# A change to a kernel

A Trainium2 kernel in raw Bass. Each change is traced through the code before it is run; then its result is given, and at the end why.

## The inputs

From the reference program:

~~~python
D_MODEL = 1024
BATCH = 1
SEQ = 256
DEPTH = 2
DEC_BATCH = 8
DEC_SEQ = 1
PAST_LEN = 2048
PAGE_SIZE = 128
N_EVEN = (DEPTH + 1) // 2
N_ODD = DEPTH // 2
MIX_A = D_MODEL // 2
MIX_B = D_MODEL - MIX_A
HG_HEAD_DIM = 128
HG_HEADS = MIX_A // HG_HEAD_DIM
GDN_HEAD_DIM = 128
GDN_HEADS = MIX_B // GDN_HEAD_DIM
GDN_CONV = 4
POOL_WINDOWS = (2, 4, 8, 16)
POOL_GROUPS = len(POOL_WINDOWS)
POOL_GROUP_DIM = D_MODEL // POOL_GROUPS
POOL_BUF = max(POOL_WINDOWS) - 1
D_FF = ((8 * D_MODEL // 3 + 127) // 128) * 128
IN_EVEN = 4 * MIX_A + 4 * MIX_B + 2 * GDN_HEADS
HG_CHUNK = 32
GDN_CHUNK = 64
EPS = 1e-6
kernel_name = 'hybrid_hgrn2_gdn_pool_decoder_step'
~~~

The reference program's inputs, by name, type and shape:

~~~text
x_prompt: float32 [1, 256, 1024]
x_sample: float32 [8, 1, 1024]
state_hgrn: float32 [1, 8, 4, 128, 128]
state_gdn: float32 [1, 8, 4, 128, 128]
state_gdn_conv: float32 [1, 8, 3, 1536]
state_pool: float32 [1, 8, 15, 1024]
hgrn_lb: float32 [1, 512]
w_in_even: float32 [1, 1024, 4104]
hgrn_norm_w: float32 [1, 128]
gdn_conv_w: float32 [1, 4, 1536]
gdn_a_log: float32 [1, 4]
gdn_dt_bias: float32 [1, 4]
gdn_norm_w: float32 [1, 128]
w_out_even: float32 [1, 1024, 1024]
pool_w_in: float32 [1, 1024, 1024]
pool_w_group: float32 [1, 4, 256, 256]
pool_scale: float32 [1, 1024]
norm_ffn1: float32 [2, 1024]
ffn1_w_gate: float32 [2, 1024, 2816]
ffn1_w_up: float32 [2, 1024, 2816]
ffn1_w_down: float32 [2, 2816, 1024]
norm_mix: float32 [2, 1024]
norm_ffn2: float32 [2, 1024]
ffn2_w_gate: float32 [2, 1024, 2816]
ffn2_w_up: float32 [2, 1024, 2816]
ffn2_w_down: float32 [2, 2816, 1024]
final_norm: float32 [1024]
~~~

## The kernel

This version passes the check below. Parts that the changes do not touch are left out, as marked.

~~~python
from contextlib import ExitStack
import numpy as np
import concourse.bass as bass
from concourse import mybir
F32 = mybir.dt.float32
F32R = mybir.dt.float32r
BF16 = mybir.dt.bfloat16
U16 = mybir.dt.uint16
ALU = mybir.AluOpType
ACT = mybir.ActivationFunctionType
P = 128
EPS = 1e-6
PROMPT, NSAMP = 256, 8
TOK = PROMPT + NSAMP
CH = PROMPT // P
D, DFF = 1024, 2816
KD, KF = D // P, DFF // P
BLK = 256
NB = DFF // BLK
HEADS, DH = 4, 128
MIX = D // 2
CONV = 4
CT = 3 * MIX // P
HALF = TOK // 2
WINDOWS = (2, 4, 8, 16)
PBUF = max(WINDOWS) - 1
PAD = PBUF + 1
# ... lines 28 to 32 left out
READ = {1: 4, 2: 5, 4: 6, 5: 7}
# ... lines 34 to 40 left out
S_FFN = [0, FFN_SLOTS + 40, 2 * FFN_SLOTS + 40, 3 * FFN_SLOTS + 48]
# ... lines 42 to 47 left out
def build(nc, A, O_):
    (state_hgrn, state_gdn, state_conv, state_pool, w_in, a_log, dt_bias, w_out, pool_in, pool_grp,
     f1g, f1u, f1d, f2g, f2u, f2d, x_t, params, conv_hist, w_ab) = A
    (y_prompt, y_sample, hg_p, gdn_p, conv_p, pool_p, hg_s, gdn_s, conv_s, pool_s) = O_
    FFN_W = [(f1g[0], f1u[0], f1d[0]), (f2g[0], f2u[0], f2d[0]),
             (f1g[1], f1u[1], f1d[1]), (f2g[1], f2u[1], f2d[1])]
    FFN_NORM = [0, 2, 3, 5]
    ctx = ExitStack()
    with ctx:
# ... lines 57 to 63 left out
        x = sb("x", [P, KD, TOK])
        hn = sb("hn", [P, KD, TOK])
        rstd = sb("rstd", [P, TOK])
        ident = sb("ident", [P, P])
# ... lines 68 to 75 left out
        WAB = sb("WAB", [P, KD, 32])
        SEL = sb("SEL", [P, 4, NSAMP])
        ab8 = sb("ab8", [8, 8])
        with ExitStack() as ffn_space:
            x_hi = sb("x_hi", [P, KD, TOK], F32R, ffn_space)
            x_lo = sb("x_lo", [P, KD, TOK], F32R, ffn_space)
            a_hi = sb("a_hi", [P, KF, TOK], F32R, ffn_space)
# ... lines 83 to 85 left out
        XH = sb("XH", [P, KD * TOK])
        XL = sb("XL", [P, KD * TOK])
        HS1, HS2 = XL[:, 0:512], XL[:, 512:1024]
        PT = sb("PT", [P, 32, TOK])
        C = sb("C", [P, CT, TOK])
        O = sb("O", [P, KD, TOK])
        DEC = sb("DEC", [P, 8, P])
        AT = sb("AT", [P, 8, P])
        with ExitStack() as xw_space:
            xw_hi = sb("xw_hi", [P, KD, TOK], F32R, xw_space)
            xw_lo = sb("xw_lo", [P, KD, TOK], F32R, xw_space)
# ... lines 97 to 103 stand in the diff
        VT = XVK[:, 8:16, :]
        KT = XVK[:, 16:24, :]
        VN = sb("VN", [P, 8, P])
        KTf = KT.rearrange("p i n -> p (i n)")
        QK4 = KTf[:, 128:256].rearrange("p (h bh bl m) -> p h bh bl m", h=4, bh=2, bl=4)
        READS = KTf[:, 256:768]
        HQ4 = KTf[:, 768:896].rearrange("p (y z bh bl m) -> p y z bh bl m", y=2, z=2, bh=2, bl=4)
        HREADS = (KTf[:, 896:1024], KTf[:, 0:128])
        QE = sb("QE", [P, 4, P])
        S1 = sb("S1", [P, 4, P])
        S2 = sb("S2", [P, 4, P])
        PTf = PT[:, :, :].rearrange("p a b -> p (a b)")
        QP, KS = PTf[:, 16 * TOK:16 * TOK + 1024], PTf[:, 16 * TOK + 1024:16 * TOK + 2048]
        ATT = PTf[:, 16 * TOK + 2048:16 * TOK + 3072].rearrange("p (i n) -> p i n", n=P)
        hnf = hn[:, :, :].rearrange("p a b -> p (a b)")
        QG, TOTS = hnf[:, 0:1024], hnf[:, 1024:2048]
        HVT = PTf[:, 0:1024].rearrange("p (i n) -> p i n", n=P)
        HKT = PTf[:, 1024:2048].rearrange("p (i n) -> p i n", n=P)
        GG = sb("GG", [P, 4, TOK])
        SBUFS = sb("SBUFS", [P, 2, NSAMP, P])
# ... lines 124 to 139 left out
        KM = sb("KM", [96, HEADS, P], F32R)
        VM = sb("VM", [96, NSAMP, P], F32R)
        fold = sb("fold", [P, 32])
        headm = sb("headm", [96, HEADS])
        diagm = sb("diagm", [96, NSAMP])
        WV = sb("WV", [P, 5, 32])
        CB = sb("CB", [P, CT, 24])
# ... lines 147 to 149 left out
        rsam = sb("rsam", [P, NSAMP])
        GB = XVK[0:8, :, :].rearrange("p i n -> p (i n)")[:, 0:8 * TOK].rearrange("p (a t) -> p a t", a=8)
        PBUFR = SBUFS[:, :, :, :].rearrange("p a b n -> p (a b n)")
        ps = ctx.enter_context(nc.psum_tensor("ps", [P, 8, 512], F32))
# ... lines 154 to 159 left out
        (hi_done, lo_done, used, silu_done, prod_done, ahi_done, alo_done, res_done,
         x_done, sq_done, ss_done, root_done, rstd_done, xwhi_done, xwlo_done,
         gate_done, sg_done, p_ready, const_done,
         pooled, dve_chain, act_chain, pool_chain) = [sem(n) for n in (
             "hi_done", "lo_done", "used", "silu_done", "prod_done", "ahi_done",
             "alo_done", "res_done", "x_done", "sq_done", "ss_done", "root_done", "rstd_done",
             "xwhi_done", "xwlo_done", "gate_done", "sg_done", "p_ready", "const_done", "pooled", "dve_chain",
             "act_chain", "pool_chain")]
        stage_sem = {}
        def st(name):
# ... lines 170 to 176 stand in the diff
            return (DEC, AT)[half][:, :, :].rearrange("p a b -> p (a b)").rearrange("p (a n) -> p a n", n=256)
        def tile_of(n, z):
            return ORDER5[z] if n == 5 else z
        def parts(n):
            return (x_hi, x_lo) if n == 1 else (xw_hi, xw_lo)
        def sum_bank(n):
            return SUMB[n]
        def v(base, i, per):
            return base if i is None else base + i * per
        def samples_stored(eng, bufs=range(6)):
# ... lines 187 to 199 left out
        def conv_acc(c):
            return (DEC, AT, VN)[c // 4][:, :, :].rearrange("p a b -> p (a b)")[:, c % 4 * PROMPT:(c % 4 + 1) * PROMPT]
        def conv_sums(g, c):
            return (DEC, AT, VN)[g][:, :, :].rearrange("p a b -> p (a b)").rearrange("p (k t) -> p k t", k=4)[:, :, span(c)]
# ... lines 204 to 210 left out
        def _(sp):
# ... lines 212 to 256 left out
            for c in range(CH):
                for half in range(2):
                    sp.wait_ge(st(f"y_ok{half}"), c + 1)
                    cols_y = slice(half * 512, (half + 1) * 512)
                    sp.dma_start(y_prompt[0, c * P:(c + 1) * P, cols_y], PTf[:, c * D + half * 512:c * D + half * 512 + 512])\
                        .then_inc(st("y_out"), 16)
            sp.wait_ge(st("y_ok1"), 3)
            sp.dma_start(y_sample[:, :], PTf[:, 2 * D:2 * D + KD * NSAMP]).then_inc(st("y_out"), 16)
            sp.wait_ge(st("y_out"), 16 * 5)
        def even_scalar(act, tick, link, norm, root):
# ... lines 267 to 270 left out
            def tap0(c0):
                act.wait_ge(p_ready, c0 // 2 + 2 if c0 == 8 else (2 if c0 == 4 else 4))
                for c in range(c0, c0 + 4):
                    w = C_CONV + (CONV - 1) * CT + c
                    ins = A.activation(conv_acc(c), PT[:, 16 + c, 0:PROMPT], ACT.Identity, scale=par[:, w:w + 1])
# ... lines 276 to 292 left out
            act.wait_ge(st("conv"), 1)
# ... lines 294 to 299 left out
            A.copy(SMALL[:, 0:32], ps[:, 6, 0:32]).then_inc(st("gb_tok"), 1)
# ... lines 301 to 305 left out
            A.copy(SMALL[:, 128:160], ps[:, 7, 32:64]).then_inc(st("bs"), 1)
# ... lines 307 to 318 left out
            act.wait_ge(st("conv"), 2)
# ... lines 320 to 322 left out
            def decay_state(j):
                act.wait_ge(st(f"samp_in{j if j < 6 else j - 6}"), 16 if j < 6 else 32)
                h = j % 4
                for b in range(NSAMP):
                    col = SMALL[:, 96 + 8 * h + b:97 + 8 * h + b] if j < 4 else GG[:, h, PROMPT + b:PROMPT + b + 1]
                    ins = A.activation(SV(j)[:, b, :], SV(j)[:, b, :], ACT.Identity, scale=col)
                ins.then_inc(st("samp_dec"), 1)
            act.wait_ge(st("bs"), 1)
            for j in range(4):
                decay_state(j)
# ... lines 333 to 339 stand in the diff
            A.activation(GG[:, :, :], fa, ACT.Sigmoid).then_inc(st("hg_g"), 1)
            A.activation(ksv, fa[:, :, 0:PROMPT], ACT.Sigmoid, scale=-1.0)
            A.activation(SMALL[:, 192:224].rearrange("p (h b) -> p h b", h=4), fa[:, :, PROMPT:TOK],
                         ACT.Sigmoid, scale=-1.0)
            slots(26, 27)
            act.wait_ge(st("tiles_T"), 1)
            A.copy(VT[:, :, :], psB).then_inc(st("tiles_copied"), 1)
            slots(27, 28)
            A.activation(qpv, qa[:, :, 0:PROMPT], ACT.Silu)
            A.activation(SMALL[:, 224:256].rearrange("p (h b) -> p h b", h=4), qa[:, :, PROMPT:TOK],
# ... lines 350 to 352 left out
            A.copy(READS, ps[:, 6, :]).then_inc(st("read_rows"), 1)
# ... lines 354 to 356 left out
            A.copy(HVT, psD).then_inc(st("tiles_copied"), 1)
            act.wait_ge(st("samp_vn"), 1)
            A.copy(KVH[:, 0, :].rearrange("p (h b) -> p h b", h=4), C[:, 4:8, PROMPT:TOK])
            A.copy(KVH[:, 1, :], WV[:, 0, :]).then_inc(st("kv_hi"), 1)
            slots(31, 32)
            gates = [lambda: A.activation(PT[:, 12:16, :], PT[:, 12:16, :], ACT.Sigmoid),
                     lambda: A.activation(PT[:, 28:32, :], PT[:, 28:32, :], ACT.Silu).then_inc(st("gates"), 1)]
            def read_rows(y):
                act.wait_ge(st("samp_read"), y + 2)
                A.copy(HREADS[y], ps[:, 7, 0:128]).then_inc(st("read_rows"), 1)
            for l in range(1, LEVELS):
# ... lines 368 to 370 left out
                A.copy(X, psX).then_inc(st("inv_xc"), 1)
                if l > 1:
                    act.wait_ge(st("inv_u"), l - 1)
                    for side, bank in ((0, psV), (1, psT)):
                        if l < LEVELS - 1:
                            ins = A.copy(tiles(UP, l, side), tiles(bank, l, side))
                        else:
                            ins = A.copy(U[:, 4 * side:4 * side + 4, :], bank)
                    ins.then_inc(st("inv"), 1)
                if l == 3:
                    act.wait_ge(p_ready, 16)
                    gates[0]()
                if l == 1:
                    act.wait_ge(st("kv3"), 1)
                    A.copy(KVH[:, 0, :], SMALL[:, 192:224])
                    A.copy(KVH[:, 1, :].rearrange("p (h b) -> p h b", h=4), PT[:, 8:12, PROMPT:TOK])\
                        .then_inc(st("kv_hi"), 1)
                if l == LEVELS - 1:
# ... lines 389 to 391 left out
                    A.activation(PT[:, 12:16, :], PT[:, 12:16, :], ACT.Identity, scale=par[:, C_HGN:C_HGN + 1])
                    A.activation(PT[:, 28:32, :], PT[:, 28:32, :], ACT.Identity, scale=par[:, C_GDN:C_GDN + 1])\
# ... lines 394 to 399 left out
            A.copy(S1[:, :, :], psA[:, 0:4, :]).then_inc(st("s1"), 1)
            act.wait_ge(st("tiles_T"), 5)
            A.copy(HKT, psC).then_inc(st("tiles_copied"), 1)
            act.wait_ge(st("hs_mm"), 1)
            A.copy(HS1, ps[:, 2, :]).then_inc(st("hs1"), 1)
# ... lines 405 to 412 left out
            A.activation(RN[:, 0:HALF], ps[:, 2, 0:HALF], ACT.Sqrt, bias=eps[:, 0:1], scale=1.0 / DH).then_inc(st("norm_root"), 1)
            samples_stored(act, (4, 5))
            def round_o(tiles):
                for k in tiles:
                    act.wait_ge(st("o_norm"), k + 1)
                    A.copy(x_hi[:, k, :], O[:, k, :]).then_inc(st("o_hi"), 1)
# ... lines 419 to 425 left out
            A.activation(RN2[:, 0:HALF], ps[:, 6, 0:HALF], ACT.Sqrt, bias=eps[:, 0:1], scale=1.0 / DH).then_inc(st("norm_root"), 1)
            round_o(range(4, KD))
# ... lines 428 to 441 left out
        def _(act):
# ... lines 443 to 447 left out
            def tick(s, i=None):
# ... lines 449 to 454 left out
                nc.scalar.copy(w_hi[:, w % SPL, :], raw[:, w % RAW, :]).then_inc(hi_done, 1)
            def square(n, z, d):
                if n:
                    act.wait_ge(x_done, 8 * (n - 1) + z + 1)
# ... lines 459 to 463 left out
            def norm(n, tiles=range(KD)):
                if tiles[0] == 0:
                    nc.scalar.activation(seed[:, :], eps[:, 0:1], ACT.Sqrt)
                for z in tiles:
# ... lines 468 to 471 left out
                    else:
                        act.wait_ge(x_done, 8 * (n - 1) + z + 1)
# ... lines 474 to 478 left out
            def ffn(n):
                s0, b0 = S_FFN[n], NB * n
# ... lines 481 to 485 left out
                def round_a(b, i=None):
                    act.wait_ge(prod_done, v(b + 1, i, 2))
                    f = 2 * (b - b0) if i is None else i * 4 + 2 * (b - b0)
                    nc.scalar.copy(a_hi[:, bass.ds(f, 2), :], pr[:, :, :]).then_inc(ahi_done, 1)
                def blk(b, i=None):
                    s = s0 + 4 * (b - b0)
                    tick(s, i)
                    if b > b0:
                        round_a(b - 1, i)
                    elif n:
                        root(FFN_NORM[n])
                    tick(s + 1, i)
# ... lines 498 to 506 stand in the diff
                with act.Fori(0, NB // 2) as i:
                    blk(b0 + 1, i)
                    blk(b0 + 2, i)
                s1 = s0 + 4 * NB
                tick(s1)
                round_a(b0 + NB - 1)
                for f in range(1, 5):
                    tick(s1 + f)
                with act.Fori(0, 2 if n < 3 else 1) as i:
# ... lines 516 to 528 left out
            for y in range(4):
                if y % 2 == 0:
                    act.wait_ge(raw_in[0] if y else st("raw_half"), 16)
                nc.scalar.copy(w_hi[:, 0, y * 256:(y + 1) * 256], raw[:, 0, y * 256:(y + 1) * 256])\
# ... lines 533 to 544 left out
            for d in range(KD):
# ... lines 546 to 556 left out
            for c in range(CH):
                act.wait_ge(st("y_T"), 2 * c + 1)
                nc.scalar.activation(PTf[:, c * D:c * D + 512], ps[:, 2 + 2 * c, :], ACT.Identity,
                                     scale=rinv[:, c:c + 1]).then_inc(st("y_ok0"), 1)
            act.wait_ge(ss_done, 8)
            nc.scalar.activation(rsam[:, :], ps[:, 6, 0:NSAMP], ACT.Sqrt, bias=eps[:, 0:1]).then_inc(root_done, 1)
        def even_vector(dve, tick, link, residual, weighted, root_inverse):
# ... lines 564 to 574 left out
            def tap(c0, j):
                back = CONV - 1 - j
                for c in range(c0, c0 + 4):
                    w = C_CONV + j * CT + c
                    acc = conv_acc(c)[:, back:PROMPT]
                    ins = V.scalar_tensor_tensor(acc, PT[:, 16 + c, 0:PROMPT - back], par[:, w:w + 1], acc, ALU.mult,
                                                 ALU.add)
                return ins
            def evac(n):
                dve.wait_ge(used, S_PROJ + 2 * n + 2)
                b, z = PROJ[n], 2 * ((n + 1) % 2)
                V.tensor_tensor(PT[:, 2 * b:2 * b + 2, :], ps[:, z:z + 2, 0:TOK], rstd2, ALU.mult)\
                    .then_inc(p_ready, 1)
# ... lines 588 to 591 left out
            V.tensor_tensor(WAB[:, :, 0:8], WAB[:, :, 0:8], par[:, 8:16].unsqueeze(2).broadcast_to([P, KD, 8]), ALU.mult)\
# ... lines 593 to 626 left out
            dve.wait_ge(p_ready, 6)
            def wall(j):
                return par[:, C_CONV + j * CT:C_CONV + (j + 1) * CT].unsqueeze(2).broadcast_to([P, CT, NSAMP])
            cs = C[:, :, PROMPT:TOK]
            hist = CB[:, :, :].rearrange("p c (b r) -> p c b r", r=CONV - 1)
            tmp = SMALL[:, 256:256 + CT * NSAMP].rearrange("p (c b) -> p c b", c=CT)
            link(V.tensor_tensor(cs, PT[:, 16:28, PROMPT:TOK], wall(CONV - 1), ALU.mult))
            for j in range(CONV - 1):
                link(V.tensor_tensor(tmp, hist[:, :, :, j], wall(j), ALU.mult))
                ins = V.tensor_tensor(cs, cs, tmp, ALU.add)
                if j < CONV - 2:
                    link(ins)
            ins.then_inc(st("conv"), 1)
            dve.wait_ge(st("conv"), 1)
            dve.wait_ge(st("gate_rows"), 2)
            dve.wait_ge(st("gate_act"), 1)
            for y in range(2):
                ins = V.tensor_tensor(SMALL[0:8, 256 + 32 * y:288 + 32 * y].rearrange("p (h b) -> p h b", h=4),
                                      GB[:, 5 + y, PROMPT:TOK].unsqueeze(1).broadcast_to([8, 4, NSAMP]),
                                      ident[0:8, 4 * y:4 * y + 4].unsqueeze(2).broadcast_to([8, 4, NSAMP]), ALU.mult)
# ... lines 647 to 654 stand in the diff
            slots(15, 16)
            evacuate(7)
            link(tap(8, 1))
            tap(8, 0).then_inc(st("conv"), 1)
            dve.wait_ge(st("gb_tok"), 1)
            tokv = SMALL[:, 0:32].rearrange("p (c y j) -> p c y j", c=2, y=2)
            beta = SMALL[:, 56:64]
            V.tensor_copy(beta.rearrange("p (c h) -> p c h", c=2), tokv[:, :, 1, 4:8])
            link(V.tensor_scalar(SMALL[:, 72:80].rearrange("p (c h) -> p c h", c=2), tokv[:, :, 1, 4:8], -1.0,
                                 None, ALU.mult))
# ... lines 665 to 733 left out
            def kv_rows(y):
# ... lines 735 to 737 left out
                V.tensor_tensor(KM[:, :, :], ps[0:96, 7, 256:384].unsqueeze(1).broadcast_to([96, HEADS, P]),
                                headm[:, :].unsqueeze(2).broadcast_to([96, HEADS, P]), ALU.mult)
                V.tensor_tensor(VM[:, :, :], ps[0:96, 7, 384:512].unsqueeze(1).broadcast_to([96, NSAMP, P]),
                                diagm[:, :].unsqueeze(2).broadcast_to([96, NSAMP, P]), ALU.mult)\
                    .then_inc(st("kv_rows"), 1)
            idb = ident[:, :].unsqueeze(1).broadcast_to([P, 8, P])
# ... lines 744 to 746 left out
                return half_cols(lvl[:, m, :].bitcast(U16), l, side).unsqueeze(1).broadcast_to([P, n, P >> (l + 1), 1 << l])
            def parts_of(bank, l):
                v = bank.rearrange("p h (c j r) -> p h c j r", c=CH, r=1 << l)
                return v[:, :, 0], v[:, :, 1]
            def merge(a, l, bank):
                c0, c1 = parts_of(bank, l)
                V.copy_predicated(tiles(a[:, 4:8, :], l, 0), halves(LEVELS + l, l, 0), c0)
                return V.copy_predicated(tiles(a[:, 0:4, :], l, 1), halves(l, l, 1), c1)
            def merge_att(l):
# ... lines 756 to 762 stand in the diff
            slots(27, 28)
            dve.wait_ge(st("gdn_in"), 1)
            for side, m in ((0, LEVELS), (1, 0)):
                ins = V.copy_predicated(tiles(UP, 1, side), halves(m, 1, side), tiles(AT[:, 0:4, :], 1, side))
            ins.then_inc(st("inv"), 1)
            slots(28, 29)
            dve.wait_ge(st("tiles_T"), 2)
            V.copy_predicated(T[:, 4:8, :], mask(LEVELS), psX)
            V.copy_predicated(T[:, 0:4, :], mask(0), psX).then_inc(st("inv_tc"), 1)
            slots(29, 30)
            dve.wait_ge(st("hg_in"), 1)
            link(V.tensor_scalar(SMALL[:, 224:256], SMALL[:, 224:256], DH ** -0.5, None, ALU.mult))
            V.tensor_tensor(WV[:, 3, :], SMALL[:, 192:224], SMALL[:, 224:256], ALU.mult).then_inc(st("samp_kq"), 1)
            link(V.scalar_tensor_tensor(QG.rearrange("p (h t) -> p h t", h=4), QP.rearrange("p (h t) -> p h t", h=4),
                                        DH ** -0.5, GG[:, :, 0:PROMPT], ALU.mult, ALU.mult))
            V.tensor_scalar(QP, QP, DH ** -0.5, None, ALU.mult).then_inc(st("hg_q"), 1)
# ... lines 779 to 820 left out
            for r in range(LEVELS + 1):
# ... lines 822 to 830 left out
                if r == LEVELS:
# ... lines 832 to 836 left out
                    V.tensor_tensor(VN[:, 0:4, :], psB[:, 0:4, :], beta[:, 0:4].unsqueeze(2).broadcast_to([P, 4, P]),
# ... lines 838 to 850 left out
                if r == 1:
                    kv_parts(1, hb(SMALL[:, 192:224]), PT[:, 8:12, smp])
# ... lines 853 to 862 left out
            link(V.tensor_tensor(hb(WV[:, 4, :]), hb(ps[:, 7, 160:192]), PT[:, 8:12, smp], ALU.mult))
# ... lines 864 to 869 left out
            link(V.tensor_tensor(VN[:, 4:8, :], psA[:, 4:8, :],
                                 SMALL[:, 52:56].unsqueeze(2).broadcast_to([P, 4, P]), ALU.mult))
            V.tensor_tensor(VT[:, 4:8, :], VT[:, 4:8, :], VN[:, 4:8, :], ALU.subtract).then_inc(st("rhs1"), 1)
# ... lines 873 to 879 left out
            V.tensor_tensor(VN[:, 4:8, :], psB[:, 0:4, :], beta[:, 4:8].unsqueeze(2).broadcast_to([P, 4, P]), ALU.mult)\
# ... lines 881 to 885 left out
            V.tensor_tensor(O[:, 0:4, 0:PROMPT], psC.rearrange("p (h c) t -> p h (c t)", h=4),
                            PT[:, 12:16, 0:PROMPT], ALU.mult)
            V.tensor_tensor(O[:, 0:4, smp], O[:, 0:4, smp], PT[:, 12:16, smp], ALU.mult).then_inc(st("o_gated"), 1)
# ... lines 889 to 914 left out
            for c in range(CH):
                V.tensor_tensor(O[:, 4:8, c * P:(c + 1) * P], psA[:, 4 * c:4 * c + 4, :], PT[:, 28:32, c * P:(c + 1) * P],
                                ALU.mult)
            V.tensor_tensor(O[:, 4:8, smp], O[:, 4:8, smp], PT[:, 28:32, smp], ALU.mult).then_inc(st("o_gated"), 1)
# ... lines 919 to 938 left out
        def odd_vector(dve, tick, link, residual, root_inverse):
            V = nc.vector
            W = PAD + TOK
            up = PTf[:, 0:KD * W].rearrange("p (k t) -> p k t", k=KD)
            wa = PTf[:, KD * W:2 * KD * W].rearrange("p (k t) -> p k t", k=KD)
            wb = PTf[:, 2 * KD * W:3 * KD * W].rearrange("p (k t) -> p k t", k=KD)
            dve.wait_ge(x_done, 8 * 4)
            tick(S_PIN)
            root_inverse(4)
            link(V.memset(up[:, :, 0:PAD], 0.0))
# ... lines 949 to 952 left out
            end = PAD + PROMPT
            for m, gi in enumerate(GROUPS):
# ... lines 955 to 957 left out
                V.tensor_tensor(up[:, pair, PAD:], ps[:, z:z + 2, 0:TOK], rstd2, ALU.mult).then_inc(st("pool_u"), 1)
                dve.wait_ge(st("pool_u"), m + 1)
                if m < 3:
                    tick(S_PIN + 2 * m + 2)
                src, dst = up, wa
# ... lines 963 to 968 left out
                win = src[:, pair, PAD:PAD + PROMPT]
                u = up[:, pair, PAD:PAD + PROMPT]
# ... lines 971 to 973 left out
                us = up[:, pair, PAD + PROMPT:]
# ... lines 975 to 985 left out
        def _(dve):
# ... lines 987 to 998 left out
            def residual(scale, ended, n=None, tiles=range(KD)):
                for z in tiles:
# ... lines 1001 to 1003 left out
                    nc.vector.scalar_tensor_tensor(x[:, d, :], ps[:, (z + 2) % 8 if n == 5 else d, 0:TOK], sc, x[:, d, :], ALU.mult, ALU.add)\
                        .then_inc(x_done, 1)
# ... lines 1006 to 1020 left out
            def ffn(n):
                s0, b0 = S_FFN[n], NB * n
                def gate(b, i=None):
                    dve.wait_ge(used, v(s0 + 4 * (b - b0) + (2 if b else 3), i, 8))
                    if b > b0:
                        dve.wait_ge(alo_done, v(b, i, 2))
                    st4 = 4 * ((b - b0 + (n == 3)) % 2)
# ... lines 1028 to 1032 left out
                def prod(b, i=None):
                    dve.wait_ge(sg_done, v(b + 1, i, 2))
                    dve.wait_ge(used, v(s0 + 4 * (b - b0) + 4, i, 8))
                    st4 = 4 * ((b - b0 + (n == 3)) % 2) + 2
                    nc.vector.tensor_tensor(pr[:, :, :], sg[:, :, :], ps[:, st4:st4 + 2, 0:TOK], ALU.mult)\
                        .then_inc(prod_done, 1)
                def lo_a(b, i=None):
                    dve.wait_ge(ahi_done, v(b + 1, i, 2))
                    f = 2 * (b - b0) if i is None else i * 4 + 2 * (b - b0)
# ... lines 1042 to 1044 left out
                def blk(b, i=None):
                    s = s0 + 4 * (b - b0)
                    if b > b0:
# ... lines 1048 to 1050 left out
                    if b > b0:
# ... lines 1052 to 1061 left out
                blk(b0)
                with dve.Fori(0, NB // 2) as i:
                    blk(b0 + 1, i)
                    blk(b0 + 2, i)
                s1 = s0 + 4 * NB
                prod(b0 + NB - 1)
                tick(s1)
                lo_a(b0 + NB - 1)
# ... lines 1070 to 1073 left out
                dve.wait_ge(alo_done, b0 + NB)
# ... lines 1075 to 1079 left out
                residual(0.5, lambda d: (res_done, 7 * n + d + 1) if d < KD - 1 else (used, s1 + KF), FFN_NORM[n] + 1)
                tick(s1 + KF - 1)
            def constants():
                dve.wait_ge(st("consts"), 1)
                link(nc.vector.tensor_tensor(fold[:, :], ident[:, 0:32], ident[:, 32:64], ALU.add))
                link(nc.vector.tensor_tensor(fold[:, :], fold[:, :], ident[:, 64:96], ALU.add))
                link(nc.vector.tensor_tensor(fold[:, :], fold[:, :], ident[:, 96:128], ALU.add))
# ... lines 1087 to 1089 left out
                for b in range(2, NSAMP):
# ... lines 1091 to 1093 left out
                    if b < NSAMP - 1:
# ... lines 1095 to 1100 left out
            nc.vector.memset(mean_w[:, :], 1.0 / D).then_inc(const_done, 1)
# ... lines 1102 to 1133 left out
            for c in range(CH):
                dve.wait_ge(st("y_T"), 2 * c + 2)
                nc.vector.tensor_scalar(PTf[:, c * D + 512:(c + 1) * D], ps[:, 3 + 2 * c, :], rinv[:, c:c + 1],
# ... lines 1137 to 1141 left out
            nc.vector.tensor_tensor(PTf[:, 2 * D:2 * D + KD * NSAMP].rearrange("p (k b) -> p k b", k=KD),
                                    XH[:, :].rearrange("p (k t) -> p k t", k=KD)[:, :, PROMPT:TOK],
                                    rsam[:, :].unsqueeze(1).broadcast_to([P, KD, NSAMP]), ALU.mult).then_inc(st("y_ok1"), 1)
        def even_tensor(pe, mm, three, blk_slot, first_slots, xw_slot):
            tr = nc.tensor.transpose
# ... lines 1147 to 1149 left out
            def slots(lo, hi):
                for q in range(lo, hi):
                    n = q // 2
                    if n >= 2 and q % 2 == 0:
                        pe.wait_ge(p_ready, n - 1)
                    blk_slot(S_PROJ + q, q % 2, 2 * ((n + 1) % 2))
            ch = [(c, h) for c in range(2) for h in range(4)]
            hc = [(h, c) for h in range(4) for c in range(2)]
            pe.wait_ge(st("wab"), 1)
            for k in range(KD):
                j = 32 * (k % 4)
                ins = mm(ps[j:j + 32, 7, 0:TOK], WAB[:, k, :], x[:, k, :], start=k < 4, stop=k > 3)
            ins.then_inc(st("gb_mm"), 1)
            slots(4, 6)
            def rows_of(g):
                return part_sel[:, 24 - 8 * g:56 - 8 * g]
            pe.wait_ge(st("consts"), 2)
# ... lines 1167 to 1180 stand in the diff
            ins.then_inc(st("tok_T"), 1)
            pe.wait_ge(st("gate_rows"), 3)
            mm(ps[:, 7, 0:64], ones[0:8, :], SMALL[0:8, 256:320], start=True, stop=True).then_inc(st("gb_rows_mm"), 1)
            slots(16, 17)
            pe.wait_ge(st("gb_tok"), 1)
            gt = SMALL[:, 0:32].rearrange("p (c y j) -> p c y j", c=2, y=2)
            for c in range(CH):
                ins = mm(ps[:, 6, 32 + 4 * c:36 + 4 * c], causal[:, c, :], gt[:, c, 0, 0:4], start=True, stop=True)
            ins.then_inc(st("cum_mm"), 1)
            for i, (c, h) in enumerate(ch):
# ... lines 1191 to 1195 left out
            for y in range(2):
                for i in range(2):
                    for h in range(4):
                        ins = mm(ps[32 * h:32 * h + 32, 7, 0:HALF], rows_of(2 * y + i),
# ... lines 1200 to 1206 left out
            for y, t0 in ((0, 4), (1, 0)):
                if y:
                    pe.wait_ge(st("qk_n"), 1)
                for h in range(4):
                    rows = slice(32 * h, 32 * h + 32)
                    for i in range(2):
                        one = 32 * h + 4 * t0 + 8 * i
                        ins = mm(ps[:, 4 + h, i * HALF:(i + 1) * HALF], ident[rows, one:one + 1].broadcast_to([32, P]),
# ... lines 1215 to 1229 left out
            for i, (c, h) in enumerate(ch):
                ins = tr(psB[:, i, :], C[:, 8 + h, c * P:(c + 1) * P], ident[:, :])
# ... lines 1232 to 1234 left out
            for i in range(8):
                ins = tr(psA[:, i, :], AT[:, i, :], ident[:, :])
# ... lines 1237 to 1241 left out
            def kv_rows(y):
# ... lines 1243 to 1245 left out
                for z in range(2):
                    ins = tr(ps[0:96, 7, 256 + 128 * z:384 + 128 * z], KV3[:, z].rearrange("p a b -> p (a b)"),
                             ident[:, :])
# ... lines 1249 to 1263 left out
            for h in range(4):
                ins = tr(ps[:, 6, h * P:(h + 1) * P], READS[:, h * P:(h + 1) * P], ident[:, :])
            ins.then_inc(st("read_T"), 1)
            slots(30, 31)
            pe.wait_ge(p_ready, 15)
            for i, (h, c) in enumerate(hc):
                ins = tr(psD[:, i, :], PT[:, 8 + h, c * P:(c + 1) * P], ident[:, :])
# ... lines 1271 to 1273 left out
            pe.wait_ge(p_ready, 16)
            def read_back(y):
                pe.wait_ge(st("read_rows"), y + 2)
                tr(ps[:, 7, 256 + y * P:256 + (y + 1) * P], HREADS[y], ident[:, :]).then_inc(st("read_T"), 1)
            for r in range(LEVELS + 1):
# ... lines 1279 to 1284 left out
                if 2 <= r < LEVELS:
                    for c, bank in ((1, psV), (0, psT)):
                        for h in range(4):
                            ins = tr(bank[:, h, :], T[:, 4 * (1 - c) + h, :], ident[:, :])
                    ins.then_inc(st("inv_u"), 1)
                if r == LEVELS:
                    pe.wait_ge(st("inv"), LEVELS)
                    for i, (c, h) in enumerate(ch):
                        ins = tr(psA[:, i, :], C[:, 4 + h, c * P:(c + 1) * P], ident[:, :])
# ... lines 1294 to 1346 left out
            for h in range(4):
                ins = mm(psA[:, h, :], KT[:, h, :], VN[:, h, :], start=True, stop=True)
# ... lines 1349 to 1351 left out
            for i in range(8):
                ins = tr(psC[:, i, :], KS[:, i * P:(i + 1) * P], ident[:, :])
# ... lines 1354 to 1377 left out
            def mean_squares(y, bank):
                pe.wait_ge(st("norm_sq"), y + 2)
                for i in range(2):
                    for h in range(4):
                        ins = mm(ps[32 * h:32 * h + 32, bank, 0:HALF], rows_of(i),
                                 hn[:, 4 * y + h, i * HALF:(i + 1) * HALF], start=i == 0, stop=i == 1)
                ins.then_inc(st("norm_ss"), 1)
            def factors(y, f):
                pe.wait_ge(st("norm_r"), y + 2)
                for h in range(4):
                    rows = slice(32 * h, 32 * h + 32)
                    for i in range(2):
                        row = 32 * h + 8 * i
                        ins = mm(ps[:, 4 * y + h, i * HALF:(i + 1) * HALF], ident[rows, row:row + 1].broadcast_to([32, P]),
# ... lines 1392 to 1395 left out
            for h in range(4):
                mm(psA[:, h, :], VN[:, h, :], DEC[:, h, :], start=True, stop=True)
            for h in range(4):
# ... lines 1399 to 1401 left out
                ins = mm(psA[:, 4 + h, :], VN[:, 4 + h, :], DEC[:, 4 + h, ::-1], start=False, stop=True)
# ... lines 1403 to 1407 left out
            for h in range(4):
                ins = mm(psB[:, 4 + h, :], KT[:, 4 + h, :], VN[:, 4 + h, :], start=True, stop=True)
            ins.then_inc(st("s2_mm"), 1)
            for q, (n, half) in enumerate(WO):
# ... lines 1412 to 1415 left out
                for k4 in range(4):
# ... lines 1417 to 1424 left out
                    for j in range(2):
                        ins = three(ps[:, 2 * n + j, 0:TOK], s, k4 * BLK + j * P, x_hi[:, k, :], x_lo[:, k, :],
                                    k == 0, k == KD - 1)
                ins.then_inc(used, 1)
        def odd_tensor(pe, mm, three, first_slots, xw_slot):
            tr = nc.tensor.transpose
            W = PAD + TOK
            up = PTf[:, 0:KD * W].rearrange("p (k t) -> p k t", k=KD)
# ... lines 1433 to 1435 left out
            for d in range(KD):
# ... lines 1437 to 1439 left out
            for q in range(2, 8):
                banks = (2 * (q // 2) + 2) % 8
                if banks == sum_bank(4) and q % 2 == 0:
                    pe.wait_ge(root_done, 5)
                    pe.wait_ge(st("hist_sums"), 1)
                elif q % 2 == 0:
                    pe.wait_ge(x_done, 8 * 3 + banks + 2)
                xw_slot(S_PIN + q, q % 2, banks)
            pe.wait_ge(st("grp_in"), 32)
            for m, g in enumerate(GROUPS):
                pe.wait_ge(st("pool_d"), m + 1)
                for j in range(2):
                    for kk in range(2):
# ... lines 1453 to 1464 stand in the diff
            def three(out, s, c0, hi, lo, first, last):
                wh = w_hi[:, s % SPL, c0:c0 + P]
                wl = w_lo[:, s % SPL, c0:c0 + P]
                mm(out, wh, hi, start=first, stop=False)
                mm(out, wh, lo, start=False, stop=False)
                return mm(out, wl, hi, start=False, stop=last)
            def blk_slot(s, half, banks, i=None, k_wait=None, hi=x_hi, lo=x_lo, order=range(KD)):
                pe.wait_ge(lo_done, v(s + 1, i, 8))
                for k in order[4 * half:4 * half + 4]:
# ... lines 1474 to 1480 left out
            def xw_slot(s, half, banks, n=None, i=None):
                order = ORDER5 if n == 5 else range(KD)
                blk_slot(s, half, banks, i, n is not None and (lambda k: (xwlo_done, 8 * n + order.index(k) + 1)),
                         *parts(n), order)
            def norm(n):
                alone = range(POOLED[n], KD)
# ... lines 1487 to 1489 left out
                pe.wait_ge(pooled, n + 1)
                mm(ps[:, sum_bank(n), 0:TOK], mean_w[:, :], hn[:, tile_of(n, 0), :], start=not alone, stop=True)\
                    .then_inc(ss_done, 1)
            def first_slots(s, banks, n):
                pe.wait_ge(x_done, 8 * (n - 1) + (4 if n == 5 else banks + 2))
# ... lines 1495 to 1509 left out
            def ffn(n):
                s0, b0, nn = S_FFN[n], NB * n, FFN_NORM[n]
                def blk(b, i=None):
                    s = s0 + 4 * (b - b0)
                    banks = 4 * ((b - b0 + (n == 3)) % 2)
                    if b == b0:
                        first_slots(s, banks, nn)
                    else:
                        xw_slot(s, 0, banks, None, i)
                        xw_slot(s + 1, 1, banks, None, i)
                    if b:
                        pe.wait_ge(prod_done, v(b, i, 2))
                    if b == b0:
                        pe.wait_ge(x_done, 8 * nn)
                    xw_slot(s + 2, 0, banks + 2, nn if b == b0 and nn == 5 else None, i)
                    xw_slot(s + 3, 1, banks + 2, nn if b == b0 and nn == 5 else None, i)
                if n:
# ... lines 1527 to 1534 stand in the diff
                s1 = s0 + 4 * NB
                def down(f, ds, i=None):
                    hi, lo = (a_hi[:, f, :], a_lo[:, f, :]) if i is None else \
                        [a[:, bass.ds(i * 8 + f, 1), :].rearrange("p a t -> p (a t)") for a in (a_hi, a_lo)]
                    for d in ds:
                        ins = three(ps[:, d, 0:TOK], s1 + f, d * P, hi, lo, f == 0, f == KF - 1)
                    return ins
                pe.wait_ge(lo_done, s1 + 2)
                pe.wait_ge(alo_done, b0 + NB - 1)
                free, last = (range(4), range(4, 8)) if n == 3 else (range(4, 8), range(4))
                down(0, free)
                down(1, free)
                pe.wait_ge(prod_done, b0 + NB)
# ... lines 1548 to 1557 left out
                pe.wait_ge(alo_done, b0 + NB)
                for d in range(KD):
                    ins = down(KF - 2, [d])
                    if d == KD - 1:
                        ins.then_inc(used, 1)
                    down(KF - 1, [d]).then_inc(res_done if d < KD - 1 else used, 1)
# ... lines 1564 to 1572 left out
            def back(c, tiles):
                for d in tiles:
                    ins = nc.tensor.transpose(ps[:, 2 + 2 * c + d // 4, d % 4 * P:(d % 4 + 1) * P],
                                              XH[:, d * TOK + c * P:d * TOK + (c + 1) * P], ident[:, :])
# ... lines 1577 to 1582 left out
            pe.wait_ge(x_done, 8 * 5 + 7)
# ... lines 1584 to 1587 left out
            pe.wait_ge(pooled, 7)
# ... lines 1589 to 1595 left out
            for z in (6, 0, 7):
                ins = mm(ps[:, 6, 0:NSAMP], mean_w[:, :], hn[:, z, PROMPT:TOK], start=z == 6, stop=z == 7)
            ins.then_inc(ss_done, 1)
        @block.gpsimd
        def _(pool):
            G = nc.gpsimd
# ... lines 1602 to 1606 left out
            link(G.memset(ident[:, :], 0.0))
            G.affine_select(out=ident[:, :], in_=ident[:, :], compare_op=ALU.not_equal, fill=1.0, base=0,
                            pattern=[[-1, P]], channel_multiplier=1).then_inc(st("consts"), 1)
            link(G.memset(ab8[:, :], 0.0))
            pool.dma_start(ab8[0:4, 0:1], dt_bias.rearrange("a h -> h a")).then_inc(st("ab_in"), 16)
            pool.dma_start(ab8[0:4, 1:2], a_log.rearrange("a h -> h a")).then_inc(st("ab_in"), 16)
            link(G.memset(WAB[:, :, :], 0.0))
            pool.dma_start(WAB[:, :, 0:8], w_ab[:, :].rearrange("p (k n) -> p k n", n=8))\
                .then_inc(st("ab_in"), 16)
            def sum_squares(n):
                acc = hn[:, tile_of(n, 0), :]
                pool.wait_ge(sq_done, 8 * n + 1)
                for z in range(1, POOLED[n]):
                    pool.wait_ge(sq_done, 8 * n + z + 1)
                    ins = G.tensor_tensor(acc, acc, hn[:, tile_of(n, z), :], ALU.add)
                    if z < POOLED[n] - 1:
                        link(ins)
                ins.then_inc(pooled, 1)
            sum_squares(0)
            G.memset(causal[:, :, :], 1.0)
            link(G.memset(strict[:, :, :], 1.0))
            for c, d in ((0, 1), (1, -1)):
                G.affine_select(out=causal[:, c, :], in_=causal[:, c, :], compare_op=ALU.is_ge, fill=0.0, base=0,
                                pattern=[[d, P]], channel_multiplier=-d)
                G.affine_select(out=strict[:, c, :], in_=strict[:, c, :], compare_op=ALU.is_gt, fill=0.0, base=0,
                                pattern=[[d, P]], channel_multiplier=-d)
            G.memset(lvl[:, 0:2 * LEVELS, :], 0.0)
            link(G.tensor_copy(lvl[:, 2 * LEVELS, :], ident[:, :]))
            for l in range(LEVELS):
# ... lines 1636 to 1638 left out
                for m, side, lo, hi in ((l, 1, 0, h - 1), (LEVELS + l, 0, h, 2 * h - 1)):
                    part = lvl[:, m, :].rearrange("p (j two r) -> p j two r", two=2, r=h)[:, :, side, :]
                    link(G.memset(part, 1.0))
                    link(G.affine_select(out=part, in_=part, compare_op=ALU.is_ge, fill=0.0, base=-lo,
                                         pattern=pat, channel_multiplier=1))
                    link(G.affine_select(out=part, in_=part, compare_op=ALU.is_ge, fill=0.0, base=hi,
                                         pattern=neg, channel_multiplier=-1))
            link(G.memset(qscale[:, :], 1.0))
            for h in range(4):
                ins = G.memset(qscale[32 * h:32 * h + 16, :], DH ** -0.5)
                if h < 3:
                    link(ins)
            ins.then_inc(st("consts"), 1)
            pool.wait_ge(st("consts"), 2)
            link(G.memset(SEL[:, :, :], 1.0))
            for gi, w in enumerate(WINDOWS):
                link(G.affine_select(out=SEL[:, gi, :], in_=SEL[:, gi, :], compare_op=ALU.is_ge, fill=0.0,
                                     base=-(PBUF - (w - 1)), pattern=[[-PBUF, NSAMP]], channel_multiplier=1))
                ins = G.affine_select(out=SEL[:, gi, :], in_=SEL[:, gi, :], compare_op=ALU.is_ge, fill=0.0,
                                      base=PBUF - 1, pattern=[[PBUF, NSAMP]], channel_multiplier=-1)
            ins.then_inc(st("consts"), 1)
            outs = [0]
# ... lines 1661 to 1668 stand in the diff
            pool.wait_ge(used, 4 * NB)
            pool.dma_start(CB[:, :, :], conv_hist[:, :].rearrange("p (c r) -> p c r", c=CT)).then_inc(st("hist_in"), 16)
            load_state(0)
            pool.wait_ge(used, 4 * NB + 6)
            load_state(1)
            pool.wait_ge(used, 4 * NB + 12)
            load_state(3)
            sum_squares(1)
            link(G.memset(part_sel[:, :], 0.0))
            G.memset(part_sel[:, 24:32], 1.0).then_inc(st("consts"), 1)
            pool.wait_ge(st("consts"), 4)
            pool.wait_ge(x_done, 8)
            pool.wait_ge(used, S_PROJ + 3)
# ... lines 1682 to 1690 stand in the diff
                if l == 0:
                    gv = GG[:, :, 0:PROMPT].rearrange("p h (j two) -> p h j two", two=2)
                    out, sides = out.rearrange("p (h j) -> p h j", h=4), (gv[:, :, :, 0], gv[:, :, :, 1])
                else:
                    tv = total(l - 1).rearrange("p (j two) -> p j two", two=2)
                    sides = (tv[:, :, 0], tv[:, :, 1])
                ins = G.tensor_tensor(out, *sides, ALU.mult)
                if l < LEVELS - 1:
                    link(ins)
            ins.then_inc(st("hg_tot"), 1)
# ... lines 1701 to 1714 left out
            store(gdn_p[0, 0].rearrange("h k v -> k h v"), S2[:, :, :])
            sum_squares(2)
            sum_squares(3)
            for half in range(2):
                pool.wait_ge(used, S_FFN[2] + 10 + 12 * half)
                pool.dma_start(group_w(half), pool_grp[0, 2 * half:2 * half + 2]
                               .rearrange("g (k p) n -> p (g k) n", p=P)).then_inc(st("grp_in"), 16)
            samples_stored(pool, (0, 1))
            pool.wait_ge(used, S_FFN[2] + 34)
            pool.dma_start(PBUFR[0:NSAMP * PBUF, 0:D], state_pool[0].rearrange("b r n -> (b r) n"))\
# ... lines 1725 to 1743 stand in the diff
    out = {name: inputs[name] for name in _INS}
    w = inputs["w_in_even"]
    out["w_in_even"] = w[:, :, :16 * BLK]
    for name in _BLOCKED:
        out[name] = slots(out[name])
    tokens = np.concatenate([inputs["x_prompt"][0], inputs["x_sample"][:, 0]])
    out["x"] = tokens.reshape(TOK, KD, P).transpose(2, 1, 0).reshape(P, KD * TOK)
    norms = [inputs[name][l] for l in range(2) for name in ("norm_ffn1", "norm_mix", "norm_ffn2")]
    rows = norms + [inputs["final_norm"], inputs["pool_scale"][0], inputs["gdn_conv_w"][0], inputs["hgrn_norm_w"],
                    inputs["gdn_norm_w"]]
    out["params"] = np.concatenate([r.reshape(-1, P) for r in rows]).T
    out["conv_hist"] = inputs["state_gdn_conv"][0].reshape(NSAMP * (CONV - 1), CT, P).transpose(2, 1, 0).reshape(P, -1)
# ... lines 1756 to 1763 stand in the diff
    nc = bacc.Bacc("TRN2", target_bir_lowering=False, num_devices=1)
    arrays, ins, outs = {}, [], []
    for name, a in layout(inputs).items():
        a = np.ascontiguousarray(a)
        arrays[f"in_{name}"] = a
        ins.append(nc.dram_tensor(f"in_{name}", a.shape, mybir.dt.from_np(a.dtype), kind="ExternalInput").ap())
    for i, shape in enumerate(_OUTS):
        outs.append(nc.dram_tensor(f"out_{i}", shape, F32, kind="ExternalOutput").ap())
    build(nc, ins, outs)
    r = run_bass_kernel_spmd(nc, [arrays], core_ids=[0])
    return gather([r.results[0][f"out_{i}"] for i in range(len(_OUTS))])
~~~

## The check

Each version is built for the chip and then run in the instruction-level simulator with its race detector on. The run must end, and the outputs must be finite and agree with the reference within bounds. A version can fail by a data race, a semaphore race, a deadlock, NaN or inf, wrong values, a read of memory that it has not written, or a refusal by the build. The simulator fills memory that was never written with NaN and refuses most reads of bytes that still belong to an earlier tile.

## Change 1, to the kernel above

~~~diff
--- before.py
+++ after.py
@@ -97,7 +97,7 @@
         TU = sb("TU", [P, 16, P])
         T = TU[:, 0:8, :]
         U = TU[:, 8:16, :]
-        CROW = TU[:, :, :].rearrange("p i n -> p (i n)")[:, 0:CT * P]
+        CROW = TU[:, :, :].rearrange("p i n -> p (i n)")[:, 0:CT * 11]
         XVK = sb("XVK", [P, 24, P])
         UP = TU[:, 8:12, :]
         X = XVK[:, 0:4, :]
@@ -170,7 +170,7 @@
             if name not in stage_sem:
                 stage_sem[name] = sem(name)
             return stage_sem[name]
-        PROW = VN[:, 0:2, :].rearrange("p i n -> p (i n)")
+        PROW = VN[:, 0:2, :].rearrange("p i n -> p (i n)")[:, 0:KD * 23]
         block = ctx.enter_context(nc.Block())
         rstd2 = rstd[:, :].unsqueeze(1).broadcast_to([P, 2, TOK])
         def group_w(half):
@@ -333,7 +333,7 @@
                 slots(22 + j, 23 + j)
             act.wait_ge(p_ready, 10)
             act.wait_ge(st("conv"), 2)
-            act.wait_ge(st("crow_T"), 1)
+            act.wait_ge(st("crow"), 1)
             qa, fa = PT[:, 0:4, :], PT[:, 4:8, :]
             qpv = QP.rearrange("p (h t) -> p h t", h=4)
             ksv = KS.rearrange("p (h t) -> p h t", h=4)
@@ -498,9 +498,6 @@
                     tick(s + 2, i)
                     if b == 0:
                         root(FFN_NORM[n])
-                    if (n, b) == (3, b0):
-                        act.wait_ge(st("prow_T"), 1)
-                        nc.scalar.copy(PROW, ps[:, 3, 0:256]).then_inc(st("prow"), 1)
                     silu(b, i)
                     tick(s + 3, i)
                 blk(b0)
@@ -647,8 +644,7 @@
             ins.then_inc(st("gate_rows"), 1)
             slots(13, 14)
             evacuate(6)
-            dve.wait_ge(st("crow_T"), 1)
-            V.tensor_copy(CROW[0:11, :].rearrange("p (b n) -> p b n", n=512), ps[0:11, 4:7, :]).then_inc(st("crow"), 1)
+            dve.wait_ge(st("crow"), 1)
             slots(14, 15)
             dve.wait_ge(st("tap0"), 3)
             link(tap(8, 2))
@@ -756,7 +752,7 @@
                 return V.copy_predicated(tiles(ATT, l, 1),
                                          halves(l, l, 1, 8),
                                          tiles(psC, l, 1))
-            dve.wait_ge(st("conv_rows_out"), 32)
+            dve.wait_ge(st("conv_rows_out"), 16)
             V.tensor_copy(T[:, :, :], idb)
             slots(26, 27)
             link(V.tensor_copy(UP, idb[:, 0:4, :]))
@@ -1167,14 +1163,9 @@
             pe.wait_ge(st("gb_parts"), 1)
             mm(ps[0:8, 7, 0:TOK], fold[:, 0:8], RN2[:, :], start=True, stop=True).then_inc(st("gb_mm"), 1)
             slots(6, 14)
-            pe.wait_ge(p_ready, 6)
-            for c in range(CT):
-                ins = tr(ps[0:11, 4 + c // 4, c % 4 * P:(c % 4 + 1) * P], PT[:, 16 + c, PROMPT - 3:TOK], ident[:, :])
-            ins.then_inc(st("crow_T"), 1)
             slots(14, 16)
             pe.wait_ge(st("gate_act"), 1)
             pe.wait_ge(st("gate_rows"), 2)
-            pe.wait_ge(st("crow"), 1)
             for c in range(2):
                 for y, row in ((0, 5), (1, 6)):
                     ins = tr(ps[:, 6, 16 * c + 8 * y:16 * c + 8 * y + 8], GB[:, row, c * P:(c + 1) * P], ident[0:8, 0:8])
@@ -1453,12 +1444,6 @@
                         w = group_w(g // 2)[:, 2 * (g % 2) + kk, j * P:(j + 1) * P]
                         ins = mm(ps[:, (2 * m + 2) % 8 + j, 0:TOK], w, hn[:, 2 * g + kk, :], start=kk == 0, stop=kk == 1)
                 ins.then_inc(st("group_done"), 1)
-            pe.wait_ge(x_done, 8 * 4 + 2)
-            for y in range(2):
-                for j in range(4):
-                    ins = mm(ps[32 * j:32 * j + 23, 3, y * P:(y + 1) * P], up[:, 2 * j + y, PAD + PROMPT - PBUF:PAD + TOK],
-                             ident[:, :], start=True, stop=True)
-            ins.then_inc(st("prow_T"), 1)
         @block.tensor
         def _(pe):
             mm = nc.tensor.matmul
@@ -1527,8 +1512,6 @@
                     blk(b0)
                 else:
                     opening(0)
-                if n == 3:
-                    pe.wait_ge(st("prow"), 1)
                 with pe.Fori(0, NB // 2) as i:
                     blk(b0 + 1, i)
                     blk(b0 + 2, i)
@@ -1661,8 +1644,8 @@
             def store(dst, src):
                 outs[0] += 16
                 pool.dma_start(dst, src).then_inc(st("stored"), 16)
-            store(conv_s[0, :, 0:CONV - 2, :], state_conv[0, :, 1:CONV - 1, :])
-            store(pool_s[0, :, 0:PBUF - 1, :], state_pool[0, :, 1:PBUF, :])
+            store(conv_s[0], state_conv[0, :, 1:CONV - 1, :])
+            store(pool_s[0], state_pool[0, :, 1:PBUF, :])
             def load_state(j):
                 src = (state_gdn if j < 4 else state_hgrn)[0, :, j % 4]
                 pool.dma_start(SV(j), src.rearrange("b k v -> k b v")).then_inc(st(f"samp_in{j if j < 6 else j - 6}"), 16)
@@ -1682,9 +1665,10 @@
             load_state(2)
             G.memset(KTf[:, 128:256], 0.0).then_inc(st("qk_zero"), 1)
             G.memset(KTf[:, 768:896], 0.0).then_inc(st("qk_zero"), 1)
+            pool.wait_ge(p_ready, 6)
+            G.tensor_copy(CROW.rearrange("p (c r) -> p c r", c=CT), PT[:, 16:16 + CT, PROMPT - 3:TOK]).then_inc(st("crow"), 1)
             pool.wait_ge(st("crow"), 1)
-            pool.dma_start(conv_p[0, 0], CROW[0:3, :]).then_inc(st("conv_rows_out"), 16)
-            pool.dma_start(conv_s[0, :, CONV - 2, :], CROW[3:11, :]).then_inc(st("conv_rows_out"), 16)
+            pool.dma_start(conv_p[:, :], CROW).then_inc(st("conv_rows_out"), 16)
             pool.wait_ge(st("hg_g"), 1)
             for l in range(LEVELS):
                 out = total(l)
@@ -1725,19 +1709,20 @@
                 .then_inc(st("pbuf_in"), 16)
             sum_squares(4)
             sum_squares(5)
+            pool.wait_ge(st("pool_u"), 4)
+            up = PTf[:, 0:KD * (PAD + TOK)].rearrange("p (k t) -> p k t", k=KD)
+            G.tensor_copy(PROW.rearrange("p (k r) -> p k r", k=KD), up[:, :, PAD + PROMPT - PBUF:PAD + TOK]).then_inc(st("prow"), 1)
             pool.wait_ge(st("prow"), 1)
-            for j in range(4):
-                store(pool_p[0, 0, :, 256 * j:256 * j + 256], PROW[32 * j:32 * j + PBUF, :])
-                store(pool_s[0, :, PBUF - 1, 256 * j:256 * j + 256], PROW[32 * j + PBUF:32 * j + PBUF + NSAMP, :])
+            store(pool_p[:, :], PROW)
             sum_squares(6)
             pool.wait_ge(st("stored"), outs[0])
 _INS = ["state_hgrn", "state_gdn", "state_gdn_conv", "state_pool", "w_in_even", "gdn_a_log", "gdn_dt_bias",
         "w_out_even", "pool_w_in", "pool_w_group", "ffn1_w_gate", "ffn1_w_up", "ffn1_w_down", "ffn2_w_gate",
         "ffn2_w_up", "ffn2_w_down"]
 _BLOCKED = ["w_in_even", "w_out_even", "pool_w_in", "ffn1_w_gate", "ffn1_w_up", "ffn2_w_gate", "ffn2_w_up"]
-_OUTS = [(1, PROMPT, D), (P, KD * NSAMP), (1, 1, HEADS, DH, DH), (1, 1, HEADS, DH, DH), (1, 1, CONV - 1, 3 * MIX),
-         (1, 1, PBUF, D), (1, NSAMP, HEADS, DH, DH), (1, NSAMP, HEADS, DH, DH), (1, NSAMP, CONV - 1, 3 * MIX),
-         (1, NSAMP, PBUF, D)]
+_OUTS = [(1, PROMPT, D), (P, KD * NSAMP), (1, 1, HEADS, DH, DH), (1, 1, HEADS, DH, DH), (P, CT * (CONV - 1 + NSAMP)),
+         (P, KD * (PBUF + NSAMP)), (1, NSAMP, HEADS, DH, DH), (1, NSAMP, HEADS, DH, DH), (1, NSAMP, CONV - 2, 3 * MIX),
+         (1, NSAMP, PBUF - 1, D)]
 def slots(w):
     return w.reshape(len(w), 2, 4, P, -1, BLK).transpose(0, 4, 1, 3, 2, 5).reshape(len(w), -1, SLOT)
 def layout(inputs):
@@ -1756,8 +1741,14 @@
     out["w_gates"] = w[0, :, 16 * BLK:].reshape(KD, P, 8).transpose(1, 0, 2).reshape(P, KD * 8)
     return out
 def gather(outs):
-    outs[1] = outs[1].reshape(P, KD, NSAMP).transpose(2, 1, 0).reshape(NSAMP, 1, D)
+    outs[1] = rows_of(outs[1], KD)[:, None]
+    conv, pooled = rows_of(outs[4], CT), rows_of(outs[5], KD)
+    outs[4], outs[5] = conv[None, None, :CONV - 1], pooled[None, None, :PBUF]
+    outs[8] = np.concatenate([outs[8], conv[None, CONV - 1:, None]], axis=2)
+    outs[9] = np.concatenate([outs[9], pooled[None, PBUF:, None]], axis=2)
     return tuple(outs)
+def rows_of(a, k):
+    return a.reshape(P, k, -1).transpose(2, 1, 0).reshape(-1, k * P)
 def kernel(**inputs):
     from concourse import bacc
     from concourse.bass_utils import run_bass_kernel_spmd
~~~

### Trace

1. The diff, in order.
   - CROW becomes 12*11 = 132 columns of TU on all partitions. PROW becomes 8*23 = 184 columns of VN.
   - The scalar engine waits on `crow` instead of `crow_T` before its sigmoids and silus.
   - FFN 3 in scalar loses the `prow_T` wait and the copy from bank 3.
   - Vector loses its copy from banks 4 to 6 and waits on `crow`. `conv_rows_out` drops from 32 to 16.
   - Tensor loses the 12 transposes and the `crow` wait, the `prow_T` matmuls, and the `prow` wait before the FFN 3 loop.
   - Two DRAM-to-DRAM stores now target whole outputs.
   - GpSimd gains a copy into CROW, a copy into PROW, and one DMA for each.
   - `_OUTS` and `gather` change shape; `rows_of` is new.

2. Shapes of the conv copy. `PT[:, 16:28, 253:264]` is [128, 12, 11] and CROW viewed as (c r) is [128, 12, 11]. The output is (128, 12*11). Both operands are fp32 SBUF, so no PSUM operand reaches GpSimd. `rows_of(outs[4], 12)` gives (11, 1536): rows 0 to 2 are the prompt tail, rows 3 to 10 the samples. `outs[8]` is (1, 8, 2, 1536) and the concatenated part is (1, 8, 1, 1536), giving three rows. This closes.

3. Shapes of the pool copy. `up[:, :, 16+256-15:16+264]` is columns 257 to 279, 23 wide, for 8 tiles: 184 columns. `rows_of(outs[5], 8)` is (23, 1024), rows 0 to 14 the prompt and 15 to 22 the samples. `outs[9]` is 14 rows plus one. The values land where the reference layout wants them.

4. Does the CROW copy meet live data? TU is allocated after `xw_space`, so it lies on xw_hi. The even projection takes `parts(1)` = x_hi, x_lo, and FFN 0 has left xw_hi by `used >= S_PROJ + 3`. GpSimd waits for `p_ready >= 6`, the count the removed transposes also used for PT 16 to 27. Later, scalar writes QP and KS in PTf from column 16*264, over the source. It now waits for `crow >= 1`, incremented on completion of the copy. Vector waits for the same count, and T is rewritten only after `conv_rows_out >= 16`, which one DMA reaches. This part is ordered.

5. Can those waits lock? GpSimd needs `p_ready` 6, raised by vector evacuations that stand before `evacuate(6)` and its new `crow` wait. Tensor no longer waits on crow. The GpSimd instructions before it wait on `used`, `sq_done`, `x_done`, GpSimd's own `pool_chain` and constants that the earlier code provides. No cycle is seen. Dropping the tensor `crow` wait also removes a guard on bank 6, but the vector read it protected is gone. Other earlier readers of bank 6 are vector's `prod` and `residual` in FFN 0.

6. `pool_u`: vector increments it once per m, for m = 0 to 3, so 4 means all four pairs of `up` are written. The vector engine issues all of these before the residual that feeds norm 5. GpSimd reaches the wait after `sum_squares(5)`, so it is already met and cannot hang. The copy then waits on `prow >= 1`, so its DMA reads finished bytes.

7. Who next writes the bytes of `up`? The allocations decide. Inside `ffn_space` come x_hi (8*264*4 = 8448 bytes), x_lo (8448) and a_hi (22*264*4 = 23232). After that space is closed come XH (8448), XL (8448) and PT. So PT starts exactly where a_hi starts, 16896 bytes above the base of x_hi. `up` is PTf columns 0 to 2239, which are a_hi tiles 0 to 8. FFN 3 writes a_hi.

8. First trip. In FFN 3, scalar's `blk(b0)` with b0 = 33 no longer waits for `prow_T`. In the loop, `blk(34)` calls `round_a(33)`, which waits for `prod_done >= 34` and copies `pr` to `a_hi[:, 0:2, :]`, PTf columns 0 to 527. GpSimd reads column group k = 0 at 257 to 279 and k = 1 at 537 to 559. Columns 257 to 279 are inside the written range. The next trip, `round_a(34)`, writes tiles 2 and 3, columns 528 to 1055, over k = 1 and k = 2 at 817 to 839. By block 37 (tiles 8 and 9, columns 2112 to 2639) the k = 7 group at 2217 to 2239 is covered too.

9. Is the scalar write ordered after the GpSimd read? `prod_done` comes from vector's `prod`, which waits on `sg_done` and `used`. `sg_done` leads back through silu, gate, rstd and root to `ss_done`, and from there to `pooled >= 6`. That increment is attached to the last add of `sum_squares(5)`, which stands before `G.tensor_copy(PROW...)` in the GpSimd program. It shows nothing about the copy behind it. The next increments from GpSimd, its own `pool_chain` aside, are `prow`, `stored` and `pooled` 7. Only GpSimd waits on `prow` in the printed lines, since the tensor wait before the loop is removed. `pooled` 7 is awaited at the final norm, after all of FFN 3.

10. Did the earlier version hold this order? Tensor read `up` in `odd_tensor`, before its FFN 3 matmuls, and scalar waited for `prow_T` before its first silu. Both links are removed and no replacement appears in scalar or vector. The Trainium skill's overview says engines run in parallel, synchronise only through semaphores, and that unsynchronised access to one memory is a hazard. In time the copy of 184 elements probably ends before the first block's up matmuls and product, so values would likely be right, but that margin is no edge.

11. PROW itself: VN's printed even-layer readers precede the stores and residuals that GpSimd has passed. Final PTf writes by scalar and vector come after `rinv`, which depends on `pooled >= 7`, issued after the copy. Those accesses close. Removing the bank 3 matmuls and scalar's copy leaves nothing on bank 3 that the `prow` wait needed to protect. The DRAM stores into whole conv_s and pool_s outputs have matching shapes.

12. The fault met first is the unordered pair: GpSimd reads `up` in PT while scalar writes a_hi over the same bytes in FFN 3. It follows from the printed allocations and waits on every schedule. Wrong values would need GpSimd to be late. The forecast is a data race report.

Verdict before the run: it fails with a data race (chance of passing: 9 in 100).

### Result

The version failed with a data race.

~~~text
RaceCondition: Single-core race (core 0)
WRITE(a_hi) without proper synchronization with prior op READ(PT) which is Pool instruction #151, but this WRITE is only synchronized with Pool instructions through #150.
Prior Instruction I-9205 :  PL TensorCopy wait:S[pool_u]>=4 out=[dt.float32@VN_set:[[1024, 128], [1, 184]]] in=[dt.float32@PT_set+257:[[8448, 128], [280, 8], [1, 23]]]  update:S[prow]++1
Current Instruction I-2085 : ACT TensorCopy out=[dt.float32r@a_hi_set:R[Activation_tmp_2092][[5808, 128], [1, 528]]] in=[dt.float32@pr_set:[[528, 128], [1, 528]]]  update:S[ahi_done]++1
~~~

## Trying a fix

Steps 8 and 9 found this. Pool `#151` is the new copy reading `PT_set+257`. The ACT write of 528 `a_hi` columns is `round_a`, ordered only through Pool `#150`, so `prow` is missed. Scalar alone writes those bytes, so its wait belongs where the `prow_T` wait stood.

~~~diff
--- before.py
+++ after.py
@@ -499,4 +499,6 @@
                     if b == 0:
                         root(FFN_NORM[n])
+                    if (n, b) == (3, b0):
+                        act.wait_ge(st("prow"), 1)
                     silu(b, i)
                     tick(s + 3, i)
~~~

`prow` is raised by completion of the copy, and every later `round_a` of FFN 3 follows the wait in scalar's program. No cycle is seen: `root(5)` before the wait already needs `sum_squares(5)`, and the copy needs only `pool_u` 4 after it. The single increment meets both waits. `up` lies wholly inside `a_hi`, so vector's `a_lo` writes miss it. The remaining risk is a second fault, perhaps on VN in left-out lines. Chance of passing: 88 in 100.

The patched version passed the check.

The pass confirms that the patch cures the fault: the missing edge is supplied, all of the change is kept, and no second fault shows in the simulator. It settles nothing about a chip. "Scalar alone writes those bytes" holds only for FFN 3: vector later writes `PTf[:, c * D + 512:(c + 1) * D]`. That `a_lo` misses `up`, and that `root(5)` needs `sum_squares(5)`, rest partly on left-out lines.

## Why change 1 failed

The deciding rule, from the message, is that a write must be ordered after the earlier read of the same bytes, and an earlier instruction of the reader's queue does not give that order. In the passing kernel tensor's `prow_T` matmuls were the reader, and scalar held `act.wait_ge(st("prow_T"), 1)`. The Trainium skill's overview says engines order only through semaphores, so a chip has the same hazard; wrong values there need a late Pool copy, and no run here shows one.

The trace in hindsight. Steps 7 to 9 decided it: the shared bytes, the 528-column write at tile 0, and `pooled` increment six standing before the copy. The message's "through #150" matches step 9. One detail of step 8 is wrong: `round_a(34)` is not in the next trip. Each trip of the `Fori` loop runs `blk(b0 + 1, i)` and `blk(b0 + 2, i)`, so it is the second `round_a` of the first trip. The columns given there are right and the verdict does not depend on it. Steps 4, 5 and 11 lean partly on left-out lines (the `square` and `slots` bodies, the later users of VN, the `rinv` lines). The patched version's pass settles in the simulator their doubts about the CROW copy, deadlock and PROW. The remark in step 10 that values would likely be right stays a guess.

To carry over. When a compute read moves to another engine and its old waits are removed, find which later tensors reuse those bytes in closed allocation scopes, and check that their first writer waits, directly or through a chain of other waits, on a semaphore incremented by the new reader itself, by a later compute instruction on its queue, or by a drain or barrier behind it, not only by an earlier instruction on its queue.
